# A change to a kernel

A Trainium2 kernel in raw Bass. Each change is traced through the code before it is run; then its result is given, and at the end why.

## The inputs

From the reference program:

~~~python
D_MODEL = 1024
BATCH = 1
SEQ = 512
DEPTH = 2
DEC_BATCH = 8
DEC_SEQ = 4
PAST_LEN = 4096
PAGE_SIZE = 128
POOL_WIDTH = 256
POOL_WINDOWS = (2, 4, 8, 16)
POOL_GROUPS = 4
POOL_GROUP_DIM = POOL_WIDTH // POOL_GROUPS
POOL_HIST = max(POOL_WINDOWS) - 1
CONV_WIDTH = 256
CONV_K = 31
CONV_HIST = CONV_K - 1
N_HEADS = 8
QK_NOPE = 64
QK_ROPE = 32
V_HEAD = 64
Q_LORA = 192
KV_LORA = 128
ROPE_BASE = 10000.0
Q_BLOCK = 128
SCONV_WIDTH = 256
SCONV_K = 3
SCONV_HIST = SCONV_K - 1
N_BRANCH = 4
IN_COLS = POOL_WIDTH + 2 * CONV_WIDTH + Q_LORA + KV_LORA + QK_ROPE + 3 * SCONV_WIDTH + N_BRANCH * D_MODEL
N_GROUPS = 4
EXPERTS_PER_GROUP = 4
N_EXPERTS = N_GROUPS * EXPERTS_PER_GROUP
TOP_K = 2
D_FF_EXPERT = 256
ALPHA = (2 * DEPTH) ** 0.25
BETA = (8 * DEPTH) ** -0.25
LN_EPS = 1e-5
RMS_EPS = 1e-6
kernel_name = 'hybrid_pool_conv_mla_shortconv_hmoe_step'
~~~

The reference program's inputs, by name, type and shape:

~~~text
x_prompt: float32 [1, 512, 1024]
x_sample: float32 [8, 4, 1024]
cache_ckv: float32 [2, 320, 128, 128]
cache_krope: float32 [2, 320, 128, 32]
state_pool: float32 [2, 8, 15, 256]
state_conv: float32 [2, 8, 30, 256]
state_sconv: float32 [2, 8, 2, 256]
page_table: int32 [8, 32]
ln1_g: float32 [2, 1024]
ln1_b: float32 [2, 1024]
ln2_g: float32 [2, 1024]
ln2_b: float32 [2, 1024]
w_in: float32 [2, 1024, 5984]
pool_w: float32 [2, 4, 64, 64]
pool_scale: float32 [2, 256]
conv_w: float32 [2, 31, 256]
conv_b: float32 [2, 256]
conv_ln_g: float32 [2, 256]
conv_ln_b: float32 [2, 256]
q_norm_g: float32 [2, 192]
kv_norm_g: float32 [2, 128]
w_uq: float32 [2, 192, 768]
w_uk: float32 [2, 128, 8, 64]
w_uv: float32 [2, 128, 8, 64]
sconv_w: float32 [2, 3, 256]
p_pool: float32 [2, 256, 1024]
p_conv: float32 [2, 256, 1024]
p_attn: float32 [2, 512, 1024]
p_sconv: float32 [2, 256, 1024]
w_o: float32 [2, 1024, 1024]
router_g: float32 [2, 1024, 4]
router_g_b: float32 [2, 4]
router_e: float32 [2, 1024, 16]
router_e_b: float32 [2, 16]
exp_w_gate: float32 [2, 16, 1024, 256]
exp_w_up: float32 [2, 16, 1024, 256]
exp_w_down: float32 [2, 16, 256, 1024]
~~~

## The kernel

This version passes the check below. Parts that the changes do not touch are left out, as marked.

~~~python
from contextlib import ExitStack
import concourse.bass as bass
from concourse import mybir
ALU = mybir.AluOpType
ACT = mybir.ActivationFunctionType
AX = mybir.AxisListType
F32 = mybir.dt.float32
I32 = mybir.dt.int32
P = 128
D = 1024
KD = D // P
SEQ = 512
DB = 8
DS = 4
HP = SEQ // 2
HS = DB * DS // 2
HN = HP + HS
N = 2 * HN
DEPTH = 2
PAGE = 128
NPAGE = 32
POOLW, POOLH = 256, 15
CONVW, CONVK, CONVH = 256, 31, 30
NH, NOPE, ROPE, VH = 8, 64, 32, 64
QL, KVL = 192, 128
SCW, SCK, SCH = 256, 3, 2
NB = 4
# ... lines 28 to 30 left out
SCALE = (NOPE + ROPE) ** -0.5
# ... lines 32 to 37 left out
SLOTS = 7
TAPS = CONVK + SCK
SLOT = 2048
LOADS = NPAGE // 8
PAIRS = LOADS // 2
# ... lines 43 to 48 left out
def columns4(t, block):
    return t[:, :, block // 2, (block % 2) * P:(block % 2 + 1) * P]
def due(k, sem, n):
    return sem, k.base.get(sem.num, 0) + n
class Chain:
    def __init__(self, k, engine, sem):
        self.k, self.engine, self.sem, self.n = k, engine, sem, 0
    def step(self, ins):
        ins.then_inc(self.sem, 1)
        self.n += 1
    def settle(self, behind=0):
        if self.n > behind:
            self.engine.wait_ge(*due(self.k, self.sem, self.n - behind))
# ... lines 62 to 66 left out
def fill(k, sp, pos, tiles, width, src):
    before = [p for p in range(pos) if p not in POS_SKIP]
    last = [n for n, p in enumerate(before) if p % SLOTS == pos % SLOTS]
    if last:
        sp.wait_ge(*due(k, k.w_free, last[-1] + 1))
    sp.dma_start(slot(k, pos, tiles, width), src).then_inc(k.w_in[pos % SLOTS], 16)
# ... lines 73 to 94 left out
def load_start(k):
    nc = k.nc
    @nc_block(nc)
    def _(block):
# ... lines 99 to 107 left out
        def _(act):
            act.dma_start(k.ident[:], k.d["c_ident"]).then_inc(k.z_out, 16)
            first_rows(k, act, 0)
            for dst, src in ((k.rot, k.d["c_rot"]), (k.sel, k.d["c_sel"]), (k.cos, k.d["c_cos"]), (k.sin, k.d["c_sin"]),
                             (k.pcnt, k.d["c_pcnt"]), (k.cmask, k.d["c_cmask"]), (k.nmask, k.d["c_nmask"]),
                             (k.row, k.d["c_row"])):
                act.dma_start(dst[:], src).then_inc(k.s_const, 16)
            pt = k.d["page_table"].rearrange("b n -> (b n)")[None, :]
            act.dma_start(k.pages[:], pt.broadcast_to([P, DB * NPAGE])).then_inc(k.s_const, 16)
# ... lines 117 to 161 left out
        def _(dve):
# ... lines 163 to 167 left out
            for h in range(2):
                dve.wait_ge(*due(k, k.s_xt, 9 + h))
                nc.vector.tensor_copy(k.xT[:, :, h, HP:HN],
                                      k.ps[:, h, 0:KD * HS].rearrange("p (f n) -> p f n", f=KD)).then_inc(k.s_xc, 1)
# ... lines 172 to 182 left out
def first_index(k, dve):
    nc = k.nc
    v = nc.vector
    ch = Chain(k, dve, k.s_idx)
    dve.wait_ge(*due(k, k.s_const, 16 * 10))
    quads = k.idxf.rearrange("p (n e) -> p n e", e=4)
    for q in range(8):
        pages = k.pages[:].rearrange("p (n q e) -> p n q e", q=8, e=4)[:, :, q, :]
# ... lines 191 to 198 left out
    diff, late, at = k.idxt[:, 0:24].rearrange("p (n e) -> p n e", e=3), k.idxt[:, 24:27], k.idxt[:, 27:32]
    page = quads[:, :, 0]
    for e in range(3):
        ch.step(v.tensor_scalar(late[:, e:e + 1], k.row[:, 0:1], 4.0 * (e + 1), None, ALU.is_ge))
    ch.step(v.tensor_tensor(diff, quads[:, :, 1:4], quads[:, :, 0:3], ALU.subtract))
    ch.settle()
    for e in range(3):
        ch.step(v.scalar_tensor_tensor(page, diff[:, :, e], late[:, e:e + 1], page, ALU.mult, ALU.add))
        ch.settle()
    ch.step(v.tensor_tensor(at[:, 0:1], late[:, 0:1], late[:, 1:2], ALU.add))
    ch.settle()
    ch.step(v.tensor_tensor(at[:, 1:2], at[:, 0:1], late[:, 2:3], ALU.add))
# ... lines 211 to 222 stand in the diff
    src = rows(k.d["w_in"], l, KD)
    if pos == POS_QK:
        both = slot(k, pos, KD, w + ROPE)
        sp.dma_start(both[:, :, 0:w], src[:, :, c:c + w]).then_inc(k.w_in[pos], 16)
        sp.dma_start(both[:, :, w:w + ROPE], src[:, :, C_KV + KVL:C_KV + KVL + ROPE]).then_inc(k.w_in[pos], 16)
    else:
        fill(k, sp, pos, KD, w, src[:, :, c:c + w])
# ... lines 230 to 234 left out
    for name, at, n in ROWS:
        queue.dma_start(k.prow[at:at + n, :], d[name][one].rearrange("a (c p) -> (a c) p", p=P)).then_inc(k.s_prm, 16)
    for at, lo, n, out in ((40, 0, P, 0), (41, P, QL - P, 0), (41, 0, 2 * P - QL, QL - P)):
# ... lines 238 to 249 left out
def project(k, l, n2):
    nc, d, ps = k.nc, k.d, k.ps
    @nc_block(nc)
    def _(block):
        @block.sync
        def _(sp):
# ... lines 256 to 261 left out
            for t, r in ((0, P), (1, QL - P)):
                src = d["w_uq"][one, t * P:t * P + r, :].rearrange("a p (h n) -> p (a h) n", h=NH)
                sp.dma_start(k.wuqn[0:r, t].rearrange("p (h n) -> p h n", h=NH), src[:, :, 0:NOPE]).then_inc(k.s_prm2, 16)
                sp.dma_start(k.wuqr[0:r, t].rearrange("p (h n) -> p h n", h=NH), src[:, :, NOPE:NOPE + ROPE]).then_inc(k.s_prm2, 16)
# ... lines 266 to 284 left out
        def _(act):
# ... lines 286 to 293 left out
            for u, (name, c, pos) in enumerate(A_UNITS):
# ... lines 295 to 297 left out
                src = ps[0:m, 2 * (n % 4):2 * (n % 4) + 2, 0:HN]
# ... lines 299 to 304 left out
                elif name == "qa":
# ... lines 306 to 310 left out
                    last = nc.scalar.activation(k.qa[0:r, c], src[0:r], ACT.Identity, scale=k.prm[0:r, 40 + c:41 + c])
                    if c == 1:
                        last = nc.scalar.copy(k.qa[r:m, c], src[r:m])
# ... lines 314 to 317 left out
                else:
                    dst = {"a": k.ga, "bg": k.dd, "cg": k.cg, "hh": k.hh}[name]
# ... lines 320 to 344 left out
        def _(pe):
# ... lines 346 to 385 left out
            for s in range(2):
                for h in range(2):
                    for c in range(2):
                        t = nc.tensor.transpose(ps[0:HS, 4 + s, h * 256 + c * P:h * 256 + (c + 1) * P], k.kcat[:, s, c, h, :], k.ident[:])
            t.then_inc(k.a_mm, 1)
            pe.wait_ge(*due(k, k.a_evac, 16))
            for h in range(2):
                for c in range(2):
                    t = nc.tensor.transpose(ps[0:HS, 6, h * 256 + c * P:h * 256 + (c + 1) * P], k.kcat[:, 2, c, h, :], k.ident[:])
            t.then_inc(k.a_mm, 1)
        @block.vector
        def _(dve):
# ... lines 398 to 404 stand in the diff
                first_index(k, dve)
            dve.wait_ge(*due(k, k.a_evac, 3))
            dve.wait_ge(*due(k, k.a_zero, 3))
            for c in range(2):
                for src, sums, view, t in ((k.up_p[:, c], k.wp, prompt, POOLH + SEQ), (k.up_s[:, c], k.ws, sample, POOLH + DS)):
                    last, step, i = src, 1, 0
                    for _ in range((2, 4)[c]):
                        lo = 64 if (c, i) in ((0, 1), (1, 3)) else 0
                        out = sums[i % 2]
                        ch.settle()
                        o, a, b = (x[lo:P, ..., s:e] for x, s, e in ((out, 2 * step - 1, t), (last, 2 * step - 1, t), (last, step - 1, t - step)))
                        ch.step(v.tensor_tensor(o, a, b, ALU.add))
                        keep = {(0, 0): 0, (0, 1): 64, (1, 2): 0, (1, 3): 64}.get((c, i))
                        if keep is not None:
                            ch.settle()
                            r = slice(keep, keep + 64)
                            dst = view(k.pooled[r, c])
# ... lines 422 to 430 left out
                        last, step, i = out, 2 * step, i + 1
# ... lines 432 to 453 left out
            ch.settle()
            v.tensor_copy(k.stat[:, 0:1], k.prm[:, 32:33]).then_inc(k.a_done, 1)
            for tap in range(SCK):
                for c in range(2):
                    for src, dst in zip(windows(k.v_p, k.v_s, c, tap), (prompt(k.cv[:, c]), sample(k.cv[:, c]))):
                        if tap == 0:
                            ch.step(v.tensor_scalar(dst, src, k.sw[:, c, 0:1], None, ALU.mult))
                        else:
                            ch.settle(3)
                            ch.step(v.scalar_tensor_tensor(dst, src, k.sw[:, c, tap:tap + 1], dst, ALU.mult, ALU.add))
# ... lines 464 to 478 stand in the diff
B_UNITS = (["krr:D", "kro:D", "qss:A", "kss:A", "cmean:D", "wuk:A", "qn0:A", "qn1:A", "cvar:A", "qn2:A", "qn3:A", "qr0:D", "qr1:D",
            "rot0:D", "rot1:D", "ql:D", "mix0:A", "mix1:A", "qrep:A"] + [f"kn{i}:A" for i in range(4)]
# ... lines 481 to 484 left out
    return sum(name.endswith(engine) for name in B_UNITS[:upto])
# ... lines 486 to 491 stand in the diff
    KEYS = 8 * 32
    fresh = ps[:, S, KEYS:2 * KEYS]
    def quadrant(b):
        return slice(32 * b, 32 * b + 32)
    def bank(name):
        return ps[:, 2 * (B_AT[name] % 4):2 * (B_AT[name] % 4) + 2, :]
    def both(name, m=P):
# ... lines 499 to 502 left out
    def _(block):
        @block.sync
        def _(sp):
# ... lines 506 to 509 left out
            for b in range(DB):
# ... lines 511 to 516 left out
            for dst, full, part, w in ((d["new_ckv_prompt"], k.ckvn, None, KVL), (d["new_krope_prompt"], k.krn, None, ROPE)):
                for i in range(4):
                    sp.dma_start(dst[one, 0, i * P:(i + 1) * P].rearrange("a t c -> (a t) c"), full[:, i, :]).then_inc(k.s_out, 16)
            for dst, part in ((d["new_ckv_sample"], k.ckvs), (d["new_krope_sample"], k.krs)):
# ... lines 521 to 557 stand in the diff
            def take(name):
                act.wait_ge(*due(k, k.b_mm, B_AT[name] + 1))
            def taken(ins):
                ins.then_inc(k.b_A, 1)
            def queries(i):
                take(f"qn{i}")
                for e in range(2):
                    t = s.copy(k.q96[0:NOPE, 2 * i + e], both(f"qn{i}")[NOPE * e:NOPE * e + NOPE])
                taken(t)
            take("qss")
            s.activation(k.rq[:, 0:4], bank("qss")[:, 0, 0:4], ACT.Sqrt, scale=1.0 / QL, bias=k.eps[:, 1:2])
# ... lines 569 to 585 left out
            for c in range(2):
                s.activation(k.bb[:, c], k.yc[:, c], ACT.Silu, scale=k.prm[:, 36 + c:37 + c], bias=k.prm[:, 38 + c:39 + c]).then_inc(k.b_sq, 1)
# ... lines 588 to 602 left out
            for i in range(TURNS + 2):
                j = i - 2
                if j >= 0:
                    if j >= 1:
                        act.wait_ge(*due(k, k.c_v, j))
                    for e in range(2):
                        act.wait_ge(*due(k, k.c_t, 2 * j + e + 1))
                        s.copy(k.probT[:, e, 0:width(j)], ps[:, T + e, 0:width(j)]).then_inc(k.c_pt, 1)
                if i < TURNS:
                    act.wait_ge(*due(k, k.c_m, i + 1))
                    if i >= 3:
                        act.wait_ge(*due(k, k.c_t, 2 * (i - 2)))
# ... lines 615 to 623 stand in the diff
                act.wait_ge(*due(k, k.d_m, u + 3))
                if u >= 1:
                    act.wait_ge(*due(k, k.d_pt, 2 * u))
                s.activation(k.prob2.rearrange("p (j i n) -> p i j n", j=8, n=32), ps[:, 0:4, 0:KEYS].rearrange("p i (j n) -> p i j n", n=32),
                             ACT.Exp, bias=k.nmx[:, h, i + 1:i + 2], scale=SCALE, accum_out=k.sums[:, h, i + 1:i + 2]).then_inc(k.d_exp, 1)
                s.activation(k.fade[:, h, i:i + 1], k.mxs[:, h, i:i + 1], ACT.Exp, bias=k.nmx[:, h, i + 1:i + 2], scale=SCALE).then_inc(k.d_fade, 1)
                for g in range(2):
                    act.wait_ge(*due(k, k.d_pt, 2 * u + g + 1))
                    if u == 0:
                        act.wait_ge(*due(k, k.c_v, TURNS))
                    else:
                        act.wait_ge(*due(k, k.d_pv, 2 * u + g - 1))
                    s.copy(k.pT[:, g].rearrange("p j n -> p (j n)"), ps[:, T + g, :]).then_inc(k.d_ptc, 1)
        @block.vector
        def _(dve):
# ... lines 639 to 663 left out
            v.tensor_scalar(k.rqp[:], k.rq[:, 0:4], SCALE, None, ALU.mult).then_inc(k.b_qn, 1)
            v.tensor_scalar(k.nrq[:], k.rq[:, 0:4], -SCALE, None, ALU.mult).then_inc(k.b_qn, 1)
# ... lines 666 to 706 left out
            i = v.tensor_tensor(k.qrep[:, 4].rearrange("p b (n t) -> p b n t", n=NH), bank("qdr")[:, 0, 0:256].rearrange("p (n b t) -> p b n t", n=NH, t=DS),
                                k.rq[:, 4:36].rearrange("p (b t) -> p b t", t=DS)[:, :, None, :].broadcast_to([P, DB, NH, DS]), ALU.mult)
            taken(i)
            def divide(i):
                dve.wait_ge(*due(k, k.c_exp, 2 * i + 2))
                ch.step(v.reciprocal(k.rs[:, i, :], k.sm[:, i, :]))
                ch.settle()
# ... lines 714 to 716 left out
            def block_keep(qb):
                dve.wait_ge(*due(k, k.c_v, 4 * qb + 4))
# ... lines 719 to 735 stand in the diff
                dve.wait_ge(*due(k, k.d_pv, 2 * u + 2))
                dve.wait_ge(*due(k, k.d_o, u + 1))
                v.scalar_tensor_tensor(k.outs[:, h, :], k.outs[:, h, :], k.fade[:, h, i:i + 1], ps[:, V, 0:P], ALU.mult, ALU.add).then_inc(k.d_o, 1)
                if i == LOADS - 1:
                    ch2.settle()
                    ch2.step(v.reciprocal(k.sums[:, h, 0:1], k.sums[:, h, 0:1]))
                    ch2.settle()
                    dve.wait_ge(*due(k, k.d_o, u + 2))
                    v.tensor_scalar(k.outs[:, h, :], k.outs[:, h, :], k.sums[:, h, 0:1], None, ALU.mult).then_inc(k.d_fin, 1)
            def finish(h):
                dve.wait_ge(*due(k, k.d_ft, h + 1))
                v.tensor_copy(k.lat[:, :, h, :].rearrange("p n (b t) -> p b n t", t=DS),
                              ps[:, MISC, 0:P].rearrange("p (b n t) -> p b n t", b=4, n=NH)).then_inc(k.d_lat, 1)
# ... lines 749 to 754 stand in the diff
                ch.step(v.tensor_reduce(k.mx[:, i, :], s[:, :, 0:w], AX.X, ALU.max))
                ch.settle()
                v.tensor_scalar(k.nm[:, i, :], k.mx[:, i, :], k.nrq[:, i // 4:i // 4 + 1], None, ALU.mult).then_inc(k.c_m, 1)
                if i >= 1:
# ... lines 759 to 789 stand in the diff
                dve.wait_ge(*due(k, k.d_s, u + 1))
                ch2.step(v.tensor_reduce(k.top[:, u:u + 1], ps[:, 0:4, 0:KEYS], AX.XY, ALU.max))
                ch2.settle()
                ch2.step(v.tensor_tensor(k.mxs[:, h, i + 1:i + 2], k.mxs[:, h, i:i + 1], k.top[:, u:u + 1], ALU.max))
# ... lines 794 to 812 stand in the diff
                    finish(0)
            gather_values(STEPS - 1)
            finish(1)
        @block.tensor
        def _(pe):
# ... lines 818 to 904 left out
            def scores(i):
                qb, pair = i // 4, i % 4
                if i >= 2:
                    pe.wait_ge(*due(k, k.c_exp, 2 * (i - 1)))
# ... lines 909 to 912 left out
            def values(j):
                qb, pair = j // 4, j % 4
                pe.wait_ge(*due(k, k.c_pt, 2 * j + 2))
                if qb >= 2 and pair == 0:
                    pe.wait_ge(*due(k, k.c_cc, qb - 1))
                for b in range(qb + 1):
                    for e in range(2):
                        n = 2 * pair + e
                        t = m.matmul(ps[VH * e:VH * e + VH, O + qb % 2, pair * P:(pair + 1) * P], k.vh[:, b, n * VH:(n + 1) * VH],
                                     k.probT[:, e, b * P:(b + 1) * P], start=(b == 0), stop=(b == qb), skip_group_check=True)
                t.then_inc(k.c_v, 1)
            def turn(j):
                for e in range(2):
                    pe.wait_ge(*due(k, k.c_on, 2 * j + e + 1))
                    if j >= 1:
                        pe.wait_ge(*due(k, k.c_pt, 2 * j - 1 + e))
                    for b in range(j // 4 + 1):
# ... lines 930 to 936 stand in the diff
                        out = fresh[quadrant(b), h * HS:(h + 1) * HS]
                        m.matmul(out, k.qs[:, 4 * h + b, :], k.ckvT[:, h, HP:HN], start=True, stop=False, skip_group_check=True)
                        t = m.matmul(out, k.qrep[0:32, BLOCKS, 4 * h + b, :], k.krnew[0:32, h, :], start=False, stop=True, skip_group_check=True)
                t.then_inc(k.d_sn, 1)
            def cache_scores(s):
                h = s // LOADS
                pe.wait_ge(*due(k, k.d_kr, 4 * s + 4))
                pe.wait_ge(*due(k, k.d_kc, 4 * s + 4))
# ... lines 945 to 951 stand in the diff
                        for b in range(4):
# ... lines 953 to 959 stand in the diff
            def turn_probs(s, g):
                pe.wait_ge(*due(k, k.d_exp, s + 1))
# ... lines 962 to 966 left out
            def cache_values(s, g):
                pe.wait_ge(*due(k, k.d_ptc, 2 * s + g + 1))
# ... lines 969 to 990 stand in the diff
            for h in range(2):
                t = m.transpose(ps[0:HS, MISC, 2 * P + h * P:2 * P + (h + 1) * P], k.pn[:, h, :], k.ident[:])
            t.then_inc(k.d_pnt, 1)
            pe.wait_ge(*due(k, k.d_pnc, 1))
            for h in range(2):
                for b in range(4):
                    t = m.matmul(ps[quadrant(b), V, h * P:(h + 1) * P], k.pnT[0:HS, h, quadrant(b)], k.ckvs[0:HS, h, :], start=True, stop=True, skip_group_check=True)
            t.then_inc(k.d_pvn, 1)
            for s in range(STEPS):
                if s + 1 < STEPS:
# ... lines 1001 to 1009 left out
def fill_branch(k, l, sp, mp, b):
    d, tiles = k.d, BRANCH_TILES[b]
    pos = POS_BRANCH + 2 * (NB * mp + b)
    p = (d["p_pool"], d["p_conv"], d["p_attn"], d["p_sconv"])[b]
    fill(k, sp, pos, tiles, 256, rows(p, l, tiles)[:, :, 256 * mp:256 * mp + 256])
    c = C_GATE + b * D + 256 * mp
    fill(k, sp, pos + 1, KD, 256, rows(d["w_in"], l, KD)[:, :, c:c + 256])
def merge(k, l):
    nc, d, ps = k.nc, k.d, k.ps
# ... lines 1019 to 1025 left out
    def place(n):
        return POS_BRANCH + 2 * n
    def blocks(n):
        w = slot(k, place(n) + 1, KD, 256)
        return w[:, 0:H, 0:P], w[:, H:KD, 0:P], w[:, 0:H, P:2 * P], w[:, H:KD, P:2 * P]
    def sums(n):
        used = BRANCH_TILES[units[n][1]] * 256
        free = [k.ring[:, place(n) % SLOTS, used + i * H * P:used + (i + 1) * H * P] for i in range((SLOT - used) // (H * P))]
# ... lines 1034 to 1036 left out
    def _(block):
        @block.sync
# ... lines 1039 to 1045 stand in the diff
        @block.tensor
        def _(pe):
# ... lines 1048 to 1052 left out
            def project_branch(n, mi):
                b = units[n][1]
                w = slot(k, place(n), BRANCH_TILES[b], 256)
# ... lines 1056 to 1114 left out
        def _(act):
            s = nc.scalar
            act.wait_ge(*due(k, k.e_cm, 1))
            s.copy(k.cc[:, :, :, HP:HN], ps[:, 7, 0:P].rearrange("p (i h n) -> p i h n", i=4, h=2)).then_inc(k.e_c, 1)
            for n in range(len(units)):
# ... lines 1120 to 1123 left out
                s.copy(p1, A).then_inc(k.e_k, 1)
# ... lines 1125 to 1127 left out
                s.copy(u2, A).then_inc(k.e_k, 1)
# ... lines 1129 to 1131 left out
                s.copy(u3, A).then_inc(k.e_k, 1)
# ... lines 1133 to 1203 left out
def place(g):
# ... lines 1205 to 1221 left out
def norm_root(act, nc, k, s, i, r):
    act.wait_ge(*due(k, s.mv, i + 1))
    nc.scalar.activation(k.rn[0:r, i, 0:1], k.mv[0:r, i, 1:2], ACT.Sqrt, bias=k.eps[0:r, 0:1]).then_inc(s.sd, 1)
def norm_apply(act, nc, k, s, i, r, out=None):
    x = k.x1[0:r, i, :]
    act.wait_ge(*due(k, s.rs, i + 1))
    nc.scalar.activation(x if out is None else out, x, ACT.Identity, scale=k.rn[0:r, i, 0:1], bias=k.rn[0:r, i, 1:2]).then_inc(s.z, 1)
def experts(k, l, n1, n2):
    nc, d, ps = k.nc, k.d, k.ps
# ... lines 1231 to 1233 left out
    last = l == DEPTH - 1
# ... lines 1235 to 1239 left out
        at = set_of(g) * WSET
# ... lines 1241 to 1248 left out
    def _(block):
        @block.sync
        def _(sp):
            one = bass.ds(l, 1)
            sp.wait_ge(*due(k, k.s_out, 16 * (3 + 3 * DB + 8 + 4)))
# ... lines 1254 to 1257 left out
            if l:
                for n, name in enumerate(("ln2_g", "ln2_b")):
                    sp.dma_start(k.lnq[:, n, :], d[name][bass.ds(l - 1, 1)].broadcast_to([P, D])).then_inc(k.m_ln2, 16)
# ... lines 1261 to 1284 left out
            for _, e, part in FETCHES:
                if part == 0:
                    sp.wait_ge(*due(k, k.m_gu, place(earlier(e)) + 1))
                    gate_up(e)
                else:
                    sp.wait_ge(*due(k, k.m_dn, place(earlier(e)) + 1))
                    down(e)
            if last:
                sp.wait_ge(*due(k, k.m_dn, max(place(g) for g in USES if set_of(g) == WSETS) + 1))
                for n, name in enumerate(("ln2_g", "ln2_b")):
                    sp.dma_start(k.lnp[:, n, :], d[name][one].broadcast_to([P, D])).then_inc(k.m_ln2, 16)
            sp.wait_ge(*due(k, k.m_dn, max(place(g) for g in USES if set_of(g) == WSETS + 1) + 1))
# ... lines 1297 to 1309 left out
            else:
                for i, (c, r) in enumerate(TOKENS):
# ... lines 1312 to 1315 left out
                    for lo, hi, dst in Y_OF[i]:
                        sp.dma_start(dst(d), k.x1[lo:hi, i, :]).then_inc(k.z_out, 16)
                sp.wait_ge(*due(k, k.z_out, 16 * (1 + sum(len(x) for x in Y_OF))))
        @block.gpsimd
        def _(pool):
# ... lines 1321 to 1331 left out
            def gather(t):
                at = bass.IndirectOffsetOnAxis(ap=k.ids[:, ORDER[t], 0:1], axis=0)
                pool.indirect_dma_start(k.xg[:, t % 2, :], None, k.x1_rows, at, bounds_check=N - 1, oob_is_err=False).then_inc(k.g_in[t % 2], 16)
            def scatter(t):
                at = bass.IndirectOffsetOnAxis(ap=k.ids[:, ORDER[t], 1:2], axis=0)
                pool.indirect_dma_start(k.y_rows, at, k.out[:, t % 2, :], None, bounds_check=2 * N - 1, oob_is_err=False).then_inc(k.y_out[t % 2], 16)
            def chosen(u, w):
                gu, dn = weights(NE + u)
                at = bass.IndirectOffsetOnAxis(ap=k.wids[:, u:u + 1], axis=0)
                dst, table = ((gu[:, 0], k.gate_table), (gu[:, 1], k.up_table), (dn, k.down_table))[w]
# ... lines 1342 to 1512 left out
        def _(act):
# ... lines 1514 to 1539 left out
            s.activation(k.ge[:], k.ge[:], ACT.Exp).then_inc(k.m_ra, 1)
            act.wait_ge(*due(k, k.m_r, 2))
            s.activation(k.e2[:], k.e2[:], ACT.Exp).then_inc(k.m_ra, 1)
            def keep_rows(t):
# ... lines 1544 to 1546 left out
                s.copy(k.xgT[:, t % 2].rearrange("p (b f) n -> p b (f n)", b=2), ps[:, 4:6, :]).then_inc(k.m_xtc, 1)
            def keep_out(t):
# ... lines 1549 to 1551 left out
                s.copy(k.out[:, t % 2, 0:512], ps[:, 0, :]).then_inc(k.m_yA, 1)
# ... lines 1553 to 1563 left out
            def turned(i, half=KD):
                c, r = TOKENS[i]
                act.wait_ge(*due(k, n2.t, i + 1))
                for f in range(half):
                    t = s.activation(flat[:, f, c:c + r], ps[:, 4 + 2 * (i % 2) + f // 4, (f % 4) * P:(f % 4) * P + r], ACT.Identity,
                                     scale=k.prm[:, f:f + 1], bias=k.prm[:, KD + f:KD + f + 1])
# ... lines 1570 to 1581 left out
        def _(dve):
            v = nc.vector
            ch = Chain(k, dve, k.m_chain)
            def step(ins):
                ch.step(ins)
                ch.settle()
# ... lines 1588 to 1590 left out
            v.tensor_reduce(k.brow[:], k.rb.rearrange("p f c -> p c f"), AX.X, ALU.add).then_inc(k.m_gr, 1)
# ... lines 1592 to 1690 left out
            v.tensor_scalar(k.ids.rearrange("p t c -> p c t"), back[:, 0:2, :], float(LOST), None, ALU.add).then_inc(k.m_ids, 1)
# ... lines 1692 to 1736 left out
            if not last:
                turned(3, KD // 2)
                turned(4, KD // 2)
            if last:
                x = k.x1[0:TOKENS[4][1], 4, :]
                dve.wait_ge(*due(k, k.m_ln2, 16 * 4))
                dve.wait_ge(*due(k, n2.z, 5))
                step(v.tensor_tensor(x, x, k.lnp[0:TOKENS[4][1], 0, :], ALU.mult))
# ... lines 1745 to 1751 stand in the diff
    pool.dma_reset(range(first, first + len(k.pool_sems)))
    pool.sem_clear(range(first, first + len(k.pool_sems)))
# ... lines 1754 to 1759 left out
def build(nc, dram):
# ... lines 1761 to 1763 left out
    with ExitStack() as ctx:
        ctx.enter_context(nc.allow_non_contiguous_dma(reason="small parameters, features onto partitions"))
        def sb(name, shape, dt=F32):
            return ctx.enter_context(nc.sbuf_tensor(name, shape, dt))
        k.ps = ctx.enter_context(nc.psum_tensor("ps", [P, 8, 512], F32))
        k.xT = sb("xT", [P, KD, 2, HN])
        STREAM = 15 * 8 * P
        ARENA = 22528
        space = sb("space", [P, STREAM + ARENA])
        stream, arena = space[:, 0:STREAM], space[:, STREAM:STREAM + ARENA]
        k.ring = stream[:, 0:SLOTS * SLOT].rearrange("p (s n) -> p s n", s=SLOTS)
        k.ident, k.ones, k.rot = sb("ident", [P, P]), sb("ones", [P, P]), sb("rot", [P, P])
# ... lines 1776 to 1783 stand in the diff
        k.prm, taps = k.par[:, 0:43], k.par[:, 43:43 + 2 * TAPS].rearrange("p (c t) -> p c t", c=2)
        k.cw, k.sw = taps[:, :, 0:CONVK], taps[:, :, CONVK:TAPS]
        k.fifth = sb("fifth", [P, 4352])
# ... lines 1787 to 1790 left out
        k.stail = k.fifth[0:HS, 2816:4352].rearrange("p (s h n) -> p s h n", s=3, h=2)
        k.wuv, k.poolw = sb("wuv", [P, NH * VH]), sb("poolw", [P, 2, P])
        k.router, k.rbias = sb("router", [P, KD, NG + NE]), sb("rbias", [P, NG + NE])
        k.stat = sb("stat", [P, 2])
        at = 0
# ... lines 1796 to 1808 left out
        at = 0
# ... lines 1810 to 1814 left out
        at = shared
        k.lat = take(NH, 2, HS)
        at = shared + 4 * 2 * HN
        k.cc = take(4, 2, HN)
        queries = at
        at = shared + 4 * 2 * HN
# ... lines 1821 to 1826 left out
        at = work + 3 * 2 * 512 + 2 * 512 + 4 * 32
        k.rqp, k.nrq, k.rq = take(4), take(4), take(36)
        at = queries + 4 * 2 * HN
        k.sqc, k.rk, k.rc = take(2, 2, HN), take(2, HN), take(2, HN)
        at = work - 2 * 2 * HN - DB * 32 - 2 * P - 2 * HS
        k.sqq = take(2, 2, HN)
        at = shared
# ... lines 1834 to 1842 left out
        at = early
        k.hpool, k.hconv, k.hsc, k.prow, k.crow = take(256), take(2, 256), take(256), take(P), take(256)
        at = work
        k.prob, k.probT = take(3, 2, 512), take(2, 512)
        k.mx, k.nm, k.sm, k.rs = (take(16, 2) for _ in range(4))
        at = work
        kr1, k.prob2, last, k.pT = take(4, 256), take(1024), take(1024), take(2, 4, P)
        at = work + 3 * 2 * 512 + 2 * 512 + 4 * 32 + 4 + 4 + 36
        k.mxs, k.nmx, k.sums, k.fade, k.top = take(2, 5), take(2, 5), take(2, 5), take(2, 4), take(STEPS)
        at = queries
        k.kT, more = take(TURNED, 1024), take(2, 1024)
        assert at <= work - DB * 32 - 2 * P - 2 * HS
# ... lines 1855 to 1861 stand in the diff
        at = queries + 4 * 2 * HN
        k.merged, k.sg = take(KD, 2, HN), take(2, 2, 2, HN)
        k.part, k.spare, late = take(3, HN), take(4 * P), take(2, KD // 2, HN)
        at = queries
# ... lines 1866 to 1869 left out
        at = WSETS * WSET - STREAM
        k.lnp = take(2, D)
        assert at <= queries + 4 * 2 * HN
        at = queries + 4 * 2 * HN
        k.h, k.hT, k.sgf, k.out = take(2, FF), take(2, 2, P), take(2, FF), take(2, D)
        assert at <= queries + 4 * 2 * HN + KD * 2 * HN
        at = queries + 4 * 2 * HN
        k.cmp, k.here, k.into, k.sent = take(MORE, NE), take(2, 5, P), take(10, TILES), take(2, 5, 3, TILES)
        at = queries + 4 * 2 * HN + KD * 2 * HN
        k.x1 = take(5, D)
        at = queries + 4 * 2 * HN + 2 * FF + 2 * 2 * P + 2 * FF + 2 * D
# ... lines 1881 to 1885 left out
        k.both, k.addr, k.far, k.none = take(5, NE), take(5, NE), take(5, NE), take(MORE)
# ... lines 1887 to 1895 left out
        k.valid, k.before = sb("valid", [P, 5]), sb("before", [P, P])
        k.first_e, k.iota_u, k.more_e, k.wrow = sb("first_e", [P, NE]), sb("iota_u", [P, MORE]), sb("more_e", [P, NE]), sb("wrow", [P, 1])
        k.iota_p, k.iota_t, k.bits = sb("iota_p", [P, P]), sb("iota_t", [P, TILES]), sb("bits", [P, 3], I32)
        k.sloti, k.tile_i = sb("sloti", [P, 2, 5], I32), sb("tile_i", [P, 2, 5], I32)
        k.over = sb("over", [P, NE], I32)
        k.wids, k.ids = sb("wids", [P, MORE], I32), sb("ids", [P, TILES, 2], I32)
        k.meta = sb("meta", [P, 2, 5, 3])
        k.x_rows = nc.dram_tensor("x_rows", [N, D], F32, kind="Internal").ap()
        k.x1_rows = nc.dram_tensor("x1_rows", [N, D], F32, kind="Internal").ap()
        k.y_rows = nc.dram_tensor("y_rows", [2 * N, D], F32, kind="Internal").ap()
        k.gate_table = d["exp_w_gate"].rearrange("l e (p k) n -> (l e p) (k n)", k=KD)
# ... lines 1907 to 1913 stand in the diff
        k.base, k.per_layer = {}, []
        def layer(name, count):
            k.per_layer.append((sem(name), count))
            return k.per_layer[-1][0]
        k.s_const, k.s_set, k.s_xt, k.s_xc, k.s_idx, k.s_rows, k.z_out = sem("s_const"), sem("s_set"), sem("s_xt"), sem("s_xc"), sem("s_idx"), sem("s_rows"), sem("z_out")
# ... lines 1919 to 1925 left out
        k.c_s, k.c_t, k.c_v, k.c_m, k.c_exp = sem("c_s"), sem("c_t"), sem("c_v"), sem("c_m"), sem("c_exp")
        k.c_on, k.c_pt, k.c_ct, k.c_cc = sem("c_on"), sem("c_pt"), sem("c_ct"), sem("c_cc")
        k.d_sn, k.d_kr, k.d_kc, k.d_s, k.d_m, k.d_exp = layer("d_sn", 1), layer("d_kr", 32), layer("d_kc", 32), layer("d_s", 8), layer("d_m", 10), layer("d_exp", 8)
        k.d_fade, k.d_pt, k.d_ptc, k.d_pv, k.d_o = layer("d_fade", 8), layer("d_pt", 16), layer("d_ptc", 16), layer("d_pv", 16), layer("d_o", 9)
        k.d_pn, k.d_pnt, k.d_pnc, k.d_pvn, k.d_fin = layer("d_pn", 2), layer("d_pnt", 1), layer("d_pnc", 1), layer("d_pvn", 1), layer("d_fin", 2)
        k.d_ft, k.d_lat, k.d_chain = layer("d_ft", 2), layer("d_lat", 2), layer("d_chain", 31)
# ... lines 1932 to 1949 left out
        k.c_in = [sem(f"c_in{i}") for i in range(KEEP)]
        k.c_inr = [sem(f"c_inr{i}") for i in range(4)]
        k.pool_sems = k.c_in + k.c_inr + [sem(f"more{i}") for i in range(5)]
        assert [s.num for s in k.pool_sems] == list(range(k.c_in[0].num, k.c_in[0].num + len(k.pool_sems)))
        k.g_in, k.y_out = k.pool_sems[0:2], k.pool_sems[2:4]
        k.o_in = [k.pool_sems[4 + 2 * i:6 + 2 * i] for i in range(WSETS + 2)]
        k.prompt_sems = [k.c_s, k.c_t, k.c_v, k.c_m, k.c_exp, k.c_on, k.c_pt, k.c_ct, k.c_cc]
# ... lines 1957 to 1986 left out
def constants():
# ... lines 1988 to 2013 left out
    row = np.zeros((P, 13), f)
# ... lines 2015 to 2035 left out
~~~

## The check

Each version is built for the chip and then run in the instruction-level simulator with its race detector on. The run must end, and the outputs must be finite and agree with the reference within bounds. A version can fail by a data race, a semaphore race, a deadlock, NaN or inf, wrong values, a read of memory that it has not written, or a refusal by the build. The simulator fills memory that was never written with NaN and refuses most reads of bytes that still belong to an earlier tile.

## Change 1, to the kernel above

~~~diff
--- before.py
+++ after.py
@@ -211,12 +211,16 @@
     ch.settle()
     ch.step(v.scalar_tensor_tensor(at[:, 2:3], at[:, 1:2], -4.0, k.row[:, 0:1], ALU.mult, ALU.add))
     ch.settle()
-    ch.step(v.tensor_scalar(at[:, 3:4], at[:, 2:3], 2.0, None, ALU.mult))
-    ch.step(v.tensor_scalar(at[:, 4:5], at[:, 2:3], 2.0, 1.0, ALU.mult, ALU.add))
+    for i in range(4):
+        ch.step(v.tensor_scalar(k.idxt[:, i:i + 1], at[:, 2:3], 4.0, float(i), ALU.mult, ALU.add))
+    for i in range(2):
+        ch.step(v.tensor_scalar(k.idxt[:, 4 + i:5 + i], at[:, 2:3], 2.0, float(i), ALU.mult, ALU.add))
     ch.settle()
     ch.step(v.tensor_scalar(k.idxr[:], page, 4.0, at[:, 2:3], ALU.mult, ALU.add))
-    for e in range(2):
-        ch.step(v.tensor_scalar(k.idx.rearrange("p (n e) -> p n e", e=2)[:, :, e], page, 8.0, at[:, 3 + e:4 + e], ALU.mult, ALU.add))
+    for i in range(4):
+        ch.step(v.tensor_scalar(k.idx.rearrange("p (n e) -> p n e", e=4)[:, :, i], page[:, 0:4], 16.0, k.idxt[:, i:i + 1], ALU.mult, ALU.add))
+    for i in range(2):
+        ch.step(v.tensor_scalar(k.idx2.rearrange("p (n e) -> p n e", e=2)[:, :, i], page[:, 4:8], 8.0, k.idxt[:, 4 + i:5 + i], ALU.mult, ALU.add))
     ch.step(v.tensor_scalar(k.before[:], k.cmask[:], 0.5 * NEG, None, ALU.is_lt))
 def projection(k, sp, l, pos):
     w, c = A_WIDTH[pos], A_COLUMN[pos]
@@ -398,7 +402,8 @@
             ch = Chain(k, dve, k.a_chain)
             v = nc.vector
             if l:
-                v.tensor_scalar(k.idx[:], k.idx[:], float(k.n_pool * PAGE // 16), None, ALU.add).then_inc(k.s_idx, 1)
+                v.tensor_scalar(k.idx[:], k.idx[:], float(k.n_pool * PAGE // 8), None, ALU.add).then_inc(k.s_idx, 1)
+                v.tensor_scalar(k.idx2[:], k.idx2[:], float(k.n_pool * PAGE // 16), None, ALU.add).then_inc(k.s_idx, 1)
                 v.tensor_scalar(k.idxr[:], k.idxr[:], float(k.n_pool * PAGE // 32), None, ALU.add).then_inc(k.s_idx, 1)
                 v.tensor_scalar(k.wrow[:], k.wrow[:], float(NE * P), None, ALU.add).then_inc(k.s_idx, 1)
             else:
@@ -464,15 +469,19 @@
             ch.settle()
             v.tensor_tensor(k.dd[:], k.dd[:], k.cv[:], ALU.mult).then_inc(k.a_done, 1)
 STEPS = 8
-WIDE = 2 * STEPS
 KEEP = 8
-AHEAD = 6
 TURNED = 6
-def load_keys(k, pool, u):
-    p, b = u // 4, u % 4
-    row = (4 * (p // PAIRS) + b) * PAIRS + p % PAIRS
-    at = bass.IndirectOffsetOnAxis(ap=k.idx[:, row:row + 1], axis=0)
-    pool.indirect_dma_start(k.ckv[u % KEEP], None, k.ckv_table, at).then_inc(k.c_in[u % KEEP], 16)
+def cached(k, s, b):
+    place, at = (2 * s + b // 2, b % 2) if s < LOADS else (4 * ((s - LOADS) // 2) + b, s % 2)
+    return place, k.ckv[place][:, 1024 * at:1024 * at + 1024]
+def load_keys(k, pool, s, b):
+    place, dst = cached(k, s, b)
+    at = bass.IndirectOffsetOnAxis(ap=k.idx[:, LOADS * b + s:LOADS * b + s + 1], axis=0)
+    pool.indirect_dma_start(dst, None, k.ckv_table, at).then_inc(k.c_in[place], 16)
+def load_wide(k, pool, u):
+    row = PAIRS * (u % 4) + u // 4
+    at = bass.IndirectOffsetOnAxis(ap=k.idx2[:, row:row + 1], axis=0)
+    pool.indirect_dma_start(k.ckv[u], None, k.ckv_table2, at).then_inc(k.c_in[u], 16)
 def load_rotary(k, pool, h, b):
     at = bass.IndirectOffsetOnAxis(ap=k.idxr[:, 4 * h + b:4 * h + b + 1], axis=0)
     pool.indirect_dma_start(k.ckr[b], None, k.kr_table, at).then_inc(k.c_inr[b], 16)
@@ -486,6 +495,7 @@
 def attend(k, l):
     nc, d, ps = k.nc, k.d, k.ps
     TURNS = 4 * 4
+    FRESH = 6
     S, T, O = 0, 4, 6
     V, MISC = 6, 7
     BLOCKS = KVL // 32
@@ -521,37 +531,46 @@
                 for h in range(2):
                     sp.dma_start(dst[one, 4 * h:4 * h + 4].rearrange("a b t c -> (a b t) c"), part[0:HS, h, :]).then_inc(k.s_out, 16)
             sp.wait_ge(*due(k, k.d_pv, 2 * (STEPS - 3) + 2))
-            fill_branch(k, l, sp, 0, 0)
+            sp.wait_ge(*due(k, k.d_kr, 4 * STEPS))
+            for b in range(2):
+                fill_branch(k, l, sp, 0, b)
         @block.gpsimd
         def _(pool):
             for b in range(4):
                 if b < 3:
                     load_rotary(k, pool, 0, b)
-                load_keys(k, pool, b)
+                load_keys(k, pool, 0, b)
             pool.wait_ge(*due(k, k.b_kr, 1))
             pool.wait_ge(*due(k, k.b_ckv, 1))
             pool.wait_ge(*due(k, k.b_z, 1))
             for b in range(4):
-                pool.wait_ge(*due(k, k.c_in[b], 16))
+                pool.wait_ge(*due(k, k.c_in[b // 2], 32))
             for g in range(2):
                 keys = prompt(k.krp[NOPE:HEADK])[:, None].broadcast_to([ROPE, 4, 2, HP])
                 nc.gpsimd.tensor_copy(k.k96[NOPE:HEADK, 4 * g:4 * g + 4].rearrange("p n (h t) -> p n h t", h=2), keys).then_inc(k.b_kk, 1)
             pool.wait_ge(*due(k, k.b_kk, 2))
             pool.wait_ge(*due(k, k.b_mm, B_AT["kn3"] + 1))
-            for u in range(4, AHEAD):
-                load_keys(k, pool, u)
-                pool.wait_ge(*due(k, k.c_in[u], 16))
+            for s in range(1, LOADS - 1):
+                for b in range(4):
+                    load_keys(k, pool, s, b)
+                    pool.wait_ge(*due(k, k.c_in[2 * s + b // 2], 16 * (b % 2 + 1)))
             pool.wait_ge(*due(k, k.s_out, 16 * (3 + 3 * DB + 8 + 4)))
             load_rotary(k, pool, 0, 3)
-            load_keys(k, pool, KEEP - 2)
+            for b in range(2):
+                load_keys(k, pool, LOADS - 1, b)
             pool.wait_ge(*due(k, k.c_v, TURNS))
-            load_keys(k, pool, KEEP - 1)
-            pool.wait_ge(*due(k, k.d_kr, 4 * LOADS))
-            for b in range(4):
-                load_rotary(k, pool, 1, b)
-            for u in range(KEEP, WIDE):
-                pool.wait_ge(*due(k, k.d_pv, 4 * (u // 4 - 1)))
-                load_keys(k, pool, u)
+            for b in range(2, 4):
+                load_keys(k, pool, LOADS - 1, b)
+            for s in range(LOADS):
+                if s == 0:
+                    pool.wait_ge(*due(k, k.d_kr, 4 * LOADS))
+                    pool.wait_ge(*due(k, k.d_s, 2))
+                    for b in range(4):
+                        load_rotary(k, pool, 1, b)
+                pool.wait_ge(*due(k, k.d_pv, 2 * s + 2))
+                pool.wait_ge(*due(k, k.d_s, s + 3))
+                for e in range(2):
+                    load_wide(k, pool, 2 * s + e)
         @block.scalar
         def _(act):
             s = nc.scalar
@@ -615,9 +634,12 @@
                     for e in range(2):
                         s.activation(k.prob[:, i % 3, e, 0:width(i)], ps[:, S + 2 * (i % 2) + e, 0:width(i)], ACT.Exp, bias=k.nm[:, i, e:e + 1],
                                      scale=k.rqp[:, i // 4:i // 4 + 1], accum_out=k.sm[:, i, e:e + 1]).then_inc(k.c_exp, 1)
-            act.wait_ge(*due(k, k.d_m, 2))
-            for h in range(2):
-                s.activation(k.pn[:, h, :], k.sn[:, h, :], ACT.Exp, bias=k.nmx[:, h, 0:1], scale=SCALE, accum_out=k.sums[:, h, 0:1]).then_inc(k.d_pn, 1)
+                if i == FRESH + 2:
+                    act.wait_ge(*due(k, k.d_m, 2))
+                    for h in range(2):
+                        s.activation(k.pn[:, h, :], k.sn[:, h, :], ACT.Exp, bias=k.nmx[:, h, 0:1], scale=SCALE, accum_out=k.sums[:, h, 0:1]).then_inc(k.d_pn, 1)
+            act.wait_ge(*due(k, k.c_v, TURNS))
+            s.copy(columns4(k.cc, 3), ps[:, O + 1, :].rearrange("p (i n) -> p i n", i=4)).then_inc(k.c_cc, 1)
             act.wait_ge(*due(k, k.c_t, 2 * TURNS))
             for u in range(STEPS):
                 h, i = u // LOADS, u % LOADS
@@ -719,17 +741,16 @@
                 v.tensor_copy(columns4(k.cc, qb), ps[:, O + qb % 2, :].rearrange("p (i n) -> p i n", i=4)).then_inc(k.c_cc, 1)
             ch2 = Chain(k, dve, k.d_chain)
             def turn_rotary(s, b):
-                if s >= 2:
-                    dve.wait_ge(*due(k, k.d_s, s - 1))
+                if s >= 3:
+                    dve.wait_ge(*due(k, k.d_s, s - 2))
                 dve.wait_ge(*due(k, k.c_inr[b], 16 * (s // LOADS + 1)))
-                v.transpose(k.krT[s % 2][:, b, :], k.ckr[b][:, KEYS * (s % LOADS):KEYS * (s % LOADS) + KEYS]).then_inc(k.d_kr, 1)
+                v.transpose(k.krT[s % 3][:, b, :], k.ckr[b][:, KEYS * (s % LOADS):KEYS * (s % LOADS) + KEYS]).then_inc(k.d_kr, 1)
             def turn_keys(u):
                 if u >= TURNED:
                     dve.wait_ge(*due(k, k.d_s, (u - TURNED) // 4 + 1))
-                s, b = u // 4, u % 4
-                wide = 4 * (s // 2) + b
-                dve.wait_ge(*due(k, k.c_in[wide % KEEP], 16 * (wide // KEEP + 1)))
-                v.transpose(k.kT[:, u % TURNED, :], k.ckv[wide % KEEP][:, 1024 * (s % 2):1024 * (s % 2) + 1024]).then_inc(k.d_kc, 1)
+                place, src = cached(k, u // 4, u % 4)
+                dve.wait_ge(*due(k, k.c_in[place], 32 if u < 4 * LOADS else 48))
+                v.transpose(k.kT[:, u % TURNED, :], src).then_inc(k.d_kc, 1)
             def gather_values(u):
                 h, i = u // LOADS, u % LOADS
                 dve.wait_ge(*due(k, k.d_fade, u + 1))
@@ -749,6 +770,12 @@
             for i in range(TURNS):
                 w = width(i)
                 dve.wait_ge(*due(k, k.c_s, i + 1))
+                if i == FRESH:
+                    dve.wait_ge(*due(k, k.d_sn, 1))
+                    ch2.step(v.tensor_copy(k.maskT[:], fresh[:, 32:32 + HS]))
+                    ch2.settle()
+                    for h in range(2):
+                        ch2.step(v.tensor_tensor(k.sn[:, h, :], fresh[:, h * HS:(h + 1) * HS], k.maskT[:], ALU.add))
                 s = ps[:, S + 2 * (i % 2):S + 2 * (i % 2) + 2, :]
                 ch.step(v.tensor_tensor(s[:, :, w - P:w], s[:, :, w - P:w], k.cmask[:, None, :].broadcast_to([P, 2, P]), ALU.add))
                 ch.settle()
@@ -759,31 +786,22 @@
                     divide(i - 1)
                 if i % 4 == 3 and i >= 7:
                     block_keep(i // 4 - 1)
+                if i == FRESH:
+                    ch2.settle()
+                    for h in range(2):
+                        ch2.step(v.reduce_max(k.mxs[:, h, 0:1], k.sn[:, h, :], AX.X))
+                    ch2.settle()
+                    for h in range(2):
+                        v.tensor_scalar(k.nmx[:, h, 0:1], k.mxs[:, h, 0:1], -SCALE, None, ALU.mult).then_inc(k.d_m, 1)
                 if 8 <= i < 12:
                     turn_rotary(0, i - 8)
             divide(TURNS - 1)
-            turn_keys(0)
-            turn_keys(1)
-            dve.wait_ge(*due(k, k.d_sn, 1))
-            ch2.step(v.tensor_copy(k.maskT[:], fresh[:, 32:32 + HS]))
-            ch2.settle()
-            for h in range(2):
-                ch2.step(v.tensor_tensor(k.sn[:, h, :], fresh[:, h * HS:(h + 1) * HS], k.maskT[:], ALU.add))
-            ch2.settle()
-            for h in range(2):
-                ch2.step(v.reduce_max(k.mxs[:, h, 0:1], k.sn[:, h, :], AX.X))
-            ch2.settle()
-            for h in range(2):
-                v.tensor_scalar(k.nmx[:, h, 0:1], k.mxs[:, h, 0:1], -SCALE, None, ALU.mult).then_inc(k.d_m, 1)
-            turn_keys(2)
-            turn_keys(3)
-            block_keep(3)
+            for b in range(4):
+                turn_keys(b)
             dve.wait_ge(*due(k, k.c_t, 2 * TURNS))
             for b in range(4):
                 turn_rotary(1, b)
             turn_keys(4)
-            dve.wait_ge(*due(k, k.d_pnt, 1))
-            v.tensor_copy(k.pnT[0:HS].rearrange("p h n -> p (h n)"), ps[0:HS, MISC, 2 * P:4 * P]).then_inc(k.d_pnc, 1)
             turn_keys(5)
             for u in range(STEPS):
                 h, i = u // LOADS, u % LOADS
@@ -794,19 +812,23 @@
                 ch2.settle()
                 v.tensor_scalar(k.nmx[:, h, i + 1:i + 2], k.mxs[:, h, i + 1:i + 2], -SCALE, None, ALU.mult).then_inc(k.d_m, 1)
                 if u == 0:
-                    dve.wait_ge(*due(k, k.d_pvn, 1))
-                    v.tensor_copy(k.outs[:].rearrange("p h n -> p (h n)"), ps[:, V, 0:2 * P]).then_inc(k.d_o, 1)
+                    dve.wait_ge(*due(k, k.d_pnt, 1))
+                    v.tensor_copy(k.pnT[0:HS].rearrange("p h n -> p (h n)"), ps[0:HS, MISC, 2 * P:4 * P]).then_inc(k.d_pnc, 1)
                 if u + 1 < STEPS:
                     turn_keys(4 * u + 6)
                     turn_keys(4 * u + 7)
+                if u == 0:
+                    dve.wait_ge(*due(k, k.d_pvn, 1))
+                    v.tensor_copy(k.outs[:].rearrange("p h n -> p (h n)"), ps[:, V, 0:2 * P]).then_inc(k.d_o, 1)
                 if u >= 1:
                     gather_values(u - 1)
                 dve.wait_ge(*due(k, k.d_fade, u + 1))
                 ch2.settle()
                 ch2.step(v.scalar_tensor_tensor(k.sums[:, h, 0:1], k.sums[:, h, 0:1], k.fade[:, h, i:i + 1], k.sums[:, h, i + 1:i + 2], ALU.mult, ALU.add))
+                for s in range(2 if u == 0 else u + 3, min(u + 4, STEPS)):
+                    for b in range(4):
+                        turn_rotary(s, b)
                 if u + 2 < STEPS:
-                    for b in range(4):
-                        turn_rotary(u + 2, b)
                     turn_keys(4 * u + 8)
                     turn_keys(4 * u + 9)
                 if u == LOADS + 1:
@@ -930,7 +952,7 @@
                         t = m.transpose(ps[:, T + e, b * P:(b + 1) * P], k.prob[:, j % 3, e, b * P:(b + 1) * P], k.ident[:])
                     t.then_inc(k.c_t, 1)
             def new_scores():
-                pe.wait_ge(*due(k, k.c_exp, 2 * TURNS - 2))
+                pe.wait_ge(*due(k, k.c_exp, 2 * FRESH - 2))
                 m.transpose(fresh[:, 32:32 + HS], k.nmask[0:HS, 0:4].rearrange("p b q -> p (b q)"), k.ident[0:HS, 0:HS])
                 for h in range(2):
                     for b in range(4):
@@ -945,7 +967,6 @@
                 if s >= 1:
                     pe.wait_ge(*due(k, k.d_exp, s))
                 else:
-                    pe.wait_ge(*due(k, k.d_m, 2))
                     pe.wait_ge(*due(k, k.c_exp, 2 * TURNS))
                 for c in range(BLOCKS + 1):
                     for i in range(4):
@@ -953,7 +974,7 @@
                             if c < BLOCKS:
                                 keys = k.kT[quadrant(i), (4 * s + b) % TURNED, :].rearrange("p (j c n) -> p c j n", j=8, n=32)[:, c]
                             else:
-                                keys = k.krT[s % 2][quadrant(i), b, :]
+                                keys = k.krT[s % 3][quadrant(i), b, :]
                             t = m.matmul(ps[quadrant(b), i, 0:KEYS], k.qrep[quadrant(i), c, 4 * h + b, :], keys,
                                          start=(c == 0), stop=(c == BLOCKS), skip_group_check=True)
                 t.then_inc(k.d_s, 1)
@@ -969,22 +990,23 @@
                 pe.wait_ge(*due(k, k.d_o, s + 1))
                 for j in range(4):
                     for b in range(4):
-                        at = 1024 * (s % 2) + (4 * g + j) * P
-                        t = m.matmul(ps[quadrant(b), V, 0:P], k.pT[:, g, j, quadrant(b)], k.ckv[(4 * (s // 2) + b) % KEEP][:, at:at + P],
+                        t = m.matmul(ps[quadrant(b), V, 0:P], k.pT[:, g, j, quadrant(b)], cached(k, s, b)[1][:, (4 * g + j) * P:(4 * g + j + 1) * P],
                                      start=(g == 0 and j == 0), stop=(g == 1 and j == 3), skip_group_check=True)
                 t.then_inc(k.d_pv, 1)
             def finish(h):
                 pe.wait_ge(*due(k, k.d_fin, h + 1))
                 m.transpose(ps[:, MISC, 0:P], k.outs[:, h, :], k.ident[:]).then_inc(k.d_ft, 1)
             for i in range(TURNS + 3):
+                if i == FRESH:
+                    new_scores()
+                if i == FRESH + 2:
+                    pe.wait_ge(*due(k, k.d_m, 2))
                 if i < TURNS:
                     scores(i)
                 if 0 <= i - 3:
                     values(i - 3)
                 if 0 <= i - 2 < TURNS:
                     turn(i - 2)
-                if i == TURNS:
-                    new_scores()
             cache_scores(0)
             pe.wait_ge(*due(k, k.d_pn, 2))
             pe.wait_ge(*due(k, k.c_cc, 4))
@@ -1039,7 +1061,7 @@
         def _(sp):
             for x in k.prompt_sems:
                 sp.sem_clear(x)
-            for n in range(1, 4 * NB):
+            for n in range(2, 4 * NB):
                 fill_branch(k, l, sp, n // NB, n % NB)
             for i in range(4):
                 fill(k, sp, POS_WO + i, 2, D, rows(d["w_o"], l, KD)[:, 2 * i:2 * i + 2, :])
@@ -1745,7 +1767,7 @@
                 v.tensor_tensor(x, x, k.lnp[0:TOKENS[4][1], 1, :], ALU.add).then_inc(k.m_y, 1)
 def forget_caches(k, pool):
     for i in range(KEEP):
-        pool.wait_ge(*due(k, k.c_in[i], 32))
+        pool.wait_ge(*due(k, k.c_in[i], 48))
     for i in range(4):
         pool.wait_ge(*due(k, k.c_inr[i], 32))
     first = k.pool_sems[0].num
@@ -1776,8 +1798,8 @@
         k.rotrep, k.sel = sb("rotrep", [P, P]), sb("sel", [P, 4 * P])
         k.cos, k.sin, k.pcnt = sb("cos", [P, N]), sb("sin", [P, N]), sb("pcnt", [P, 2, 2, HN])
         k.cmask, k.nmask = sb("cmask", [P, P]), sb("nmask", [HS, DB, 32])
-        k.row, k.pages, k.idx = sb("row", [P, 1 + 4 + 8]), sb("pages", [P, DB * NPAGE], I32), sb("idx", [P, DB * PAIRS], I32)
-        k.idxr = sb("idxr", [P, DB], I32)
+        k.row, k.pages, k.idx = sb("row", [P, 1 + 4 + 8]), sb("pages", [P, DB * NPAGE], I32), sb("idx", [P, 4 * LOADS], I32)
+        k.idx2, k.idxr = sb("idx2", [P, 4 * PAIRS], I32), sb("idxr", [P, DB], I32)
         k.idxf, k.idxt, k.pick = sb("idxf", [P, DB * LOADS]), sb("idxt", [P, DB * LOADS]), k.row[:, 5:13]
         k.rank = k.row[:, 1:5]
         k.eps, k.par = sb("eps", [P, 2]), sb("par", [P, 44 + 2 * TAPS])
@@ -1855,7 +1877,7 @@
         at = shared + NH * 2 * HS
         kr0, k.outs, k.pnT, k.maskT, k.sn, k.pn = take(4, 256), take(2, P), take(2, P), take(HS), take(2, HS), take(2, HS)
         assert at <= shared + 4 * 2 * HN
-        k.krT = [kr0, kr1]
+        k.krT = [kr0, kr1, last.rearrange("p (b n) -> p b n", b=4)]
         places = [stream[:, i * 16 * P:(i + 1) * 16 * P] for i in (4, 5, 0, 1, 2, 3)]
         k.ckv = places + [k.fifth[:, 2304:4352], more.rearrange("p c n -> p (c n)")]
         k.ckr = [stream[:, (12 + i) * 8 * P:(13 + i) * 8 * P] for i in range(3)] + [k.fifth[:, 1280:2304]]
@@ -1907,7 +1929,8 @@
         k.up_table = d["exp_w_up"].rearrange("l e (p k) n -> (l e p) (k n)", k=KD)
         k.down_table = d["exp_w_down"].rearrange("l e (p j) n -> (l e p) (j n)", j=2)
         k.n_pool = d["cache_ckv"].shape[1]
-        k.ckv_table = d["cache_ckv"].rearrange("l n (r j) c -> (l n r) (j c)", j=16)
+        k.ckv_table = d["cache_ckv"].rearrange("l n (r j) c -> (l n r) (j c)", j=8)
+        k.ckv_table2 = d["cache_ckv"].rearrange("l n (r j) c -> (l n r) (j c)", j=16)
         k.kr_table = d["cache_krope"].rearrange("l n (r j) c -> (l n r) (j c)", j=32)
         def sem(name):
             return ctx.enter_context(nc.semaphore(name))
~~~

### Trace

1. Hunks in order.
   - `first_index`: new offset columns in `idxt`, and `idx` and `idx2` built.
   - Layer update: a fourth `s_idx` increment.
   - Load helpers: `cached`, `load_keys` (8-token rows), `load_wide` (16-token rows).
   - `attend`: `FRESH = 6`; SP fills two branches; Pool order and waits change.
   - ACT: `pn` moves to i=8, and it copies block 3 from bank 7 with `c_cc`.
   - DVE: `krT` has three buffers, fresh-score work moves to i=6, `pnT` moves into u=0 and `outs` later within it, rotary runs one step further ahead.
   - PE: `new_scores` moves to i=6, a `d_m` wait moves to i=8, operands go through `cached`.
   - `merge` starts at 2. `forget_caches` waits 48. `idx2`, `last` as `krT[2]`, two table views.

2. Indices. The old rows were `page*8 + 2*at2 + e`, 16 tokens each. `idx` is now `page*16 + 4*at2 + i`, 8 tokens, column 4b+i, and `load_keys` reads `LOADS*b + s`. Step s thus gets tokens 8s..8s+7 of the quarter page, as the old pair and half gave. `idx2` column 2b+i is read as `PAIRS*(u%4) + u//4`, batches 4..7. Layer offsets `PAGE//8` and `PAGE//16` match j=8 and j=16. The `idxt[:, 0:6]` writes land on `diff`, whose last read is settled; `at[:, 2:3]` is column 29. A settle precedes the scalar reads. Any fixed `s_idx` threshold stands in lines left out.

3. Do `c_in` counts match? Step 0 uses places 0 and 1, steps 1 and 2 places 2..5, step 3 places 6 and 7, with two loads of 16 each. Pool waits 16 and then 32 in steps 1 and 2, with one DMA in flight per place. In steps 0 and 3 two fly together, but only 32 is awaited, the full sum. The wide load makes 48, which `turn_keys` awaits for u>=16 and `forget_caches` at the end. No wait for a partial count sees two DMAs in flight.

4. Overwrite by wide loads. Places 2s and 2s+1 held step s. `pool.wait_ge(*due(k, k.d_pv, 2 * s + 2))` follows both value groups of step s, and PE had waited `d_kc` for its transposes. Steps 4,5 read places 0..3; steps 6,7 read 4..7, halves s%2. Data and ordering agree.

5. Can Pool and DVE lock? `d_s` thresholds are 3,4,5,6 for s=0..3. Scores(4), d_s=5, needs places 0..3, loaded at thresholds 3 and 4. Scores(6), d_s=7, needs places 4..7, loaded at 5 and 6. `d_pv` 8 needs values(3), with d_o=4 from `gather_values(2)` at u=3. DVE needs places 6 and 7 at u=5 (`turn_keys(26)`), later than that. No cycle forms.

6. Rotary. At u=0 s=2 and 3 are turned; s=3 uses buffer 0 and waits d_s>=1, scores(0). d_kr reaches 16, d_s=2 comes from scores(1), which needs d_kr 8 and d_kc 8, met by `turn_keys(7)` earlier in u=0. Pool then reloads `ckr`. At u=1, s=4 waits d_s>=2 and `c_inr` 32. At u=4, s=7 waits d_s>=5. Each threshold is scores(s-3), the last reader of that buffer.

7. Does `krT[2]` hit live bytes? `last` is work+2048..3071, exactly `prob[:, 2]`. Its last reader is turn(14). DVE waits `c_t` 32 before rotary(1), so before rotary(2). That closes the alias.

8. Fresh scores at i=6. PE waits c_exp>=10: exps 0..4 are done, so bank 0 is free after turn 4. `fresh` is columns 256..511 of bank 0. Scores(6) then writes bank 0 too. In `values`, qb=1 has two blocks, so its width would be 256, columns 0..255; `width` itself is left out. Its `start` clears written bits over the bank and not data, as the Trainium skill's PSUM page states, and the fresh groups are already complete. Scores(7) uses banks 2 and 3. Scores(8), three blocks wide, reaches `fresh`, and PE first waits `d_m` 2.

9. Bank collision at i=6? DVE reads `fresh` after c_s 7, when scores(6) is complete, and after `d_sn`. ACT reads bank 0 only after c_m 7, issued by DVE after those reads. PE is on banks 2 and 3 for turn 7. The fresh reductions use SBUF only. For operands, c_exp>=10 transitively covers ACT's and DVE's earlier B-phase writes, including `qrep[:, 4]`.

10. Early writes to `maskT`, `sn`, `pn`, `mxs`. They lie in `shared` and beyond the `rq` area, past the `sm` columns. Their aliases are partly left out; compute engines' B-phase reads precede c_exp 10, and the `q96`/`k96` operands lie elsewhere by the arena's `queries` use. An output DMA source there cannot be excluded on the printed lines.

11. Removed `d_sn` before `turn_keys(2)`: `new_scores` is long complete, and `divide(15)` waits c_exp 32, so scores(15) has finished with the query area. Old code also wrote these before values(14) was ordered, so no new value operand is exposed.

12. `c_cc` now has three DVE and one ACT increment. Printed waits are 1, 2 and 4. ACT's increment follows c_v 16, after values(12) passed its wait for 2; 4 needs all. ACT's follows `block_keep(2)` too, through `c_on` 32 and `c_t` 32, and they read banks 7 and 6. PE waits c_cc 4 before bank 6 or 7 is reused.

13. u=0 chain. DVE issues d_m=3, waits `d_pnt`; PE needs d_pn 2 (ACT at i=8) and c_cc 4 (ACT before its u loop). `d_pnc` then frees `d_pvn`, which DVE awaits after `turn_keys(7)`. It terminates. `d_chain` stays 5+16+8+2=31.

14. SP fills. d_pv 12 ends step 5, freeing places 0..3, slots 4,5,0,1. `d_kr` 32 frees `ckr[0]` and `ckr[1]`, slot 6. Four consecutive positions starting at slot 4 give 4,5,6,0, all free. `POS_BRANCH` is left out, yet the added `d_kr` wait fits that start only. `merge` skips both filled branches.

15. Space grows by 8 int32 columns (one small tensor); the total cannot be formed.

16. Weighing: no fault follows from the printed lines. The riskiest new access is `fresh` sharing bank 0 with scores(6); column ranges for the data, step 9's order by c_s 7 and c_m 7 for the bank, and PE's `d_m` 2 wait before scores(8) close it. What remains is unseen: the arena aliases, `POS_BRANCH` and `s_idx` waits. The forecast is a pass, with a data race as the likeliest alternative.

Verdict before the run: it passes the check (chance of passing: 82 in 100).

### Result

The version passed the check. It also gave the right result on a Trainium2 chip.

## Why change 1 passed

A near version failed with a data race:

~~~text
PsumBankConflict: PSUM bank conflict (core 0): Activation READ(ps) and the earlier DVE READ(ps) both use PSUM bank 0, partitions 0-31, and nothing orders them: the earlier instruction is DVE instruction #304 and engine Activation is only synchronized with DVE instructions through #300.
Prior Instruction I-1639 : DVE TensorCopy wait:S[d_sn]>=1 out=[dt.float32@space_set+21920:[[37888, 128], [1, 16]]] in=[dt.float32@ps_set+288:[[4096, 128], [1, 16]]]  update:S[d_chain]++1
[cut]
~~~

From that version to this one:

~~~diff
--- before.py
+++ after.py
@@ -771,4 +771,10 @@
                 w = width(i)
                 dve.wait_ge(*due(k, k.c_s, i + 1))
+                if i == FRESH:
+                    dve.wait_ge(*due(k, k.d_sn, 1))
+                    ch2.step(v.tensor_copy(k.maskT[:], fresh[:, 32:32 + HS]))
+                    ch2.settle()
+                    for h in range(2):
+                        ch2.step(v.tensor_tensor(k.sn[:, h, :], fresh[:, h * HS:(h + 1) * HS], k.maskT[:], ALU.add))
                 s = ps[:, S + 2 * (i % 2):S + 2 * (i % 2) + 2, :]
                 ch.step(v.tensor_tensor(s[:, :, w - P:w], s[:, :, w - P:w], k.cmask[:, None, :].broadcast_to([P, 2, P]), ALU.add))
@@ -782,9 +788,4 @@
                     block_keep(i // 4 - 1)
                 if i == FRESH:
-                    dve.wait_ge(*due(k, k.d_sn, 1))
-                    ch2.step(v.tensor_copy(k.maskT[:], fresh[:, 32:32 + HS]))
-                    ch2.settle()
-                    for h in range(2):
-                        ch2.step(v.tensor_tensor(k.sn[:, h, :], fresh[:, h * HS:(h + 1) * HS], k.maskT[:], ALU.add))
                     ch2.settle()
                     for h in range(2):
~~~

The riskiest place is turn 6. `new_scores` has put the sample scores in `fresh`, columns 256 to 511 of bank 0, and `scores(6)` writes banks 0 and 1. Both DVE, for `maskT` and `sn`, and ACT, with the turn's Exp for e=0, read bank 0.

ACT starts that Exp on `c_m` 7, which the write of `k.nm[:, i, :]` increments. In this version the copy and the two `tensor_tensor` reads stand after the `c_s` wait and ahead of that write. DVE is strict FIFO, so `c_m` 7 covers them.

The near version issued them in the later `if i == FRESH` block, after that write. Its message names the copy into `maskT`: `ps_set+288` is 256+32, with 16 columns. It is DVE #304, while ACT is synchronized only through #300, likely the `c_m` write. The ACT instruction is cut away; likely it is turn 6's Exp for e=0.

The later block now holds only SBUF work. PE writes bank 0 next in `scores(8)`, behind `c_exp` 14 and `d_m` 2.

The deciding rule is that two engines must not touch one bank and quadrant unordered, even as two reads on different columns. It comes from the message and from the Trainium skill's PSUM page, which measured the ScalarE and VectorE read pair as an error on trn2.

The trace in hindsight. Step 9 decided it: "ACT reads bank 0 only after c_m 7, issued by DVE after those reads". That is the order that the near version lacked.

Step 14 is false in "the added `d_kr` wait fits that start only". The free slots are 4, 5, 6, 0 and 1, so a start at slot 5 gives 5, 6, 0, 1, which also needs slot 6. `POS_BRANCH` is not printed, so the start was a guess.

Step 11's "so no new value operand is exposed" does not follow. The old `d_sn` came from `new_scores` at i=16, issued after `values(13)`, so `turn_keys(2)` and `turn_keys(3)` used to follow `values(12)` and `values(13)`. `c_exp` 32 still covers `values(12)`, since ACT waits `c_v` 13 before those Exps, but `values(13)` is issued after `scores(15)` and is not covered. The old `block_keep(3)` also put `turn_keys(4)` and `turn_keys(5)` behind `values(15)`, and `c_t` 32 does not. Whether `k.vh` shares bytes with `k.kT` stands in lines left out.

Step 10 (arena aliases, output DMA sources) and the `s_idx` thresholds of step 2 rested on left-out lines. Step 15 could form no total. The pass settles these doubts for the checker's run, and the chip gave the right result.

The recounts hold: `c_exp` 10, `d_chain` 31, `c_in` 48, `d_s` thresholds 3 to 6, and work+2048 to 3071 for `last`.

To carry over. When work moved into a pipelined loop reads a PSUM bank that another engine also reads in that turn, check that every such read is issued before the instruction whose semaphore releases the other engine, or waits for the other engine's read, even if both only read and their columns differ.
